# A change to a kernel

A Trainium2 kernel in raw Bass. Each change is traced through the code before it is run; then its result is given, and at the end why.

## The inputs

From the reference program:

~~~python
D_MODEL = 2048
BATCH = 1
SEQ = 256
DEPTH = 2
N_A_LAYERS = DEPTH // 2
N_B_LAYERS = DEPTH - N_A_LAYERS
MEM_LEN = 256
MEM_HEADS = 4
MEM_HEAD_DIM = 128
MEM_WIDTH = MEM_HEADS * MEM_HEAD_DIM
MIX_WIDTH = D_MODEL
POOL_WIDTH = MIX_WIDTH - MEM_WIDTH
POOL_WINDOWS = (2, 4, 8, 16)
N_POOL_GROUPS = len(POOL_WINDOWS)
POOL_GROUP = POOL_WIDTH // N_POOL_GROUPS
DIFF_HEAD_DIM = 64
DIFF_V_DIM = 2 * DIFF_HEAD_DIM
DIFF_HEADS = POOL_WIDTH // DIFF_V_DIM
DIFF_QK_WIDTH = DIFF_HEADS * DIFF_HEAD_DIM
DIFF_V_WIDTH = DIFF_HEADS * DIFF_V_DIM
KV_WIDTH = 2 * DIFF_QK_WIDTH + DIFF_V_WIDTH
ROPE_THETA = 500000.0
ROPE_DIM = DIFF_HEAD_DIM // 4
D_FF = 4 * D_MODEL
Q_BLOCK = 128
EPS = 1e-6
NEG_INF = -1e30
DEPTH_2 = 1
LRU_WIDTH = D_MODEL
LRU_BLOCKS = 16
LRU_BLOCK_DIM = LRU_WIDTH // LRU_BLOCKS
LRU_C = 8.0
CONV_WIDTH = 4
CONV_LEFT = 2
N_HEADS = 16
N_KV_HEADS = 4
HEAD_DIM = 128
GROUP = N_HEADS // N_KV_HEADS
ATTN_WIDTH = N_HEADS * HEAD_DIM
KV_WIDTH_2 = N_KV_HEADS * HEAD_DIM
def setup_inputs(seed=0):
    out = dict(first_inputs(seed))
    for name, value in second_inputs(seed + 1).items():
        if name != "x":
            out[name + "_2"] = value
    return out
def setup_inputs(seed=0):
    import zlib
    import numpy as np
    out = dict(_drawn_inputs(seed))
    spreads = {}
    factors = {'mix_norm': 5.922,
     'mem_norm': 8.0,
     'mem_q_norm': 8.0,
     'mem_k_norm': 8.0,
     'ffn_norm': 3.266,
     'kv_norm': 6.663,
     'k_norm': 8.0,
     'q_norm': 8.0,
     'subln_norm': 63.282,
     'norm_pre_w_2': 10.231,
     'conv_b_2': 16.898,
     'lru_b_r_2': 64.0,
     'lru_b_i_2': 64.0,
     'attn_sink_2': 200.0,
     'norm_post_w_2': 106.059}
    for name, (base, spread) in spreads.items():
        noise = np.random.default_rng([zlib.crc32(name.encode()), seed]).standard_normal(out[name].shape)
        drawn = base * np.exp(spread * noise) if base else spread * noise
        out[name] = __import__('jax').numpy.asarray(drawn.astype(out[name].dtype))
    for name, factor in factors.items():
        out[name] = (out[name] * factor).astype(out[name].dtype)
    return out
~~~

## The kernel

This version passes the check below. Parts that the changes do not touch are left out, as marked.

~~~python
import itertools
import math
from contextlib import ExitStack
import numpy as np
import concourse.bass as bass
from concourse import mybir
P = 128
TOK = 256
TB = TOK // P
D = 2048
NK = D // P
GW = 512
# ... lines 13 to 18 left out
MEMW = 512
MH, MD = 4, 128
POOLW = D - MEMW
# ... lines 22 to 24 left out
DH, DK, DV = 12, 64, 128
# ... lines 26 to 28 left out
H2, HD2, KVH2 = 16, 128, 4
ROPE2 = HD2 // 8
LB = 16
# ... lines 32 to 34 left out
UTW = TOK + 3
PCOL = {}
# ... lines 37 to 41 left out
    PCOL[_name] = _at
    _at += _n
NPAR = _at
RKN, RQN, RSINK, RLAM = 0, DK, 2 * DK, 2 * DK + H2
NROW = RLAM + 4 * DK
CID, CCAUS, CBAND = 0, P, P + 3 * P
CR1 = CBAND + 2 * TOK
CR2 = CR1 + 2 * TB * ROPE1
NCON = CR2 + 2 * TB * ROPE2
# ... lines 51 to 64 left out
def at(n):
    v = n.v if isinstance(n, N) else n
    assert not isinstance(v, int) or v > 0
    return v
# ... lines 69 to 74 left out
class Schedule:
# ... lines 76 to 82 left out
        self.turns = 0
        self.staged = 0
        self.halves = 0
        self.info = {}
# ... lines 87 to 91 left out
    def at(self, eng, slab, name, *args):
        self.steps[eng].setdefault(slab, []).append((name, args))
# ... lines 94 to 112 left out
    def tail(self, slab_pe, slab_split, source, dst, kt, gain=None, lent=None):
        t = self.tails
        self.tails += 1
        if lent is not None and lent != "sd":
            self.lent[lent + 2] = t + 1
        self.at("pe", slab_pe, "tail", t, source, lent)
        self.at("act", slab_split, "tail", t, dst, kt, gain, lent)
        self.at("dve", slab_split, "tail", t, dst, kt, gain, lent)
        return t
    def turned(self, slab_turn, slab_split, source, dst, kt, gain=None, room="u0"):
        t, n = self.tails, self.turns
        self.tails += 1
        self.turns += 1
        self.at("dve", slab_turn, "turn", t, source, room)
        self.at("pool", slab_turn, "shuffle", t, n, room)
# ... lines 128 to 133 stand in the diff
        for name, off in (("qk", 3), ("exp", 4), ("pt", 8), ("hi", 10)):
            self.at("act", p + off, "att_" + name, j)
        for name, off in (("smx", 4), ("prob", 5), ("o", 9), ("lo", 10)):
            self.at("dve", p + off, "att_" + name, j)
    def roomy(self, j, p):
        for name, off in (("in", 0), ("score", 1), ("pt", 5), ("pv", 7), ("ot", 9)):
            self.at("pe", p + off, "att_" + name, j)
        for name, off in (("qk", 3), ("exp", 5), ("pt", 8), ("hi", 11)):
            self.at("act", p + off, "att_" + name, j)
        for name, off in (("smx", 4), ("prob", 6), ("o", 10), ("lo", 12)):
            self.at("dve", p + off, "att_" + name, j)
    def pair(self, i, p, score, pt):
        for name, at in (("in", p), ("score", score), ("pt", pt)):
            self.at("pe", at, "dif_" + name, i)
        for name, at, *a in (("qk", p + 3), ("exp", score + 4, 0), ("exp", score + 5, 1), ("pt", pt + 3)):
            self.at("act", at, "dif_" + name, i, *a)
        for name, at, a in (("smx", score + 3, 0), ("smx", score + 4, 1), ("prob", score + 5, 0),
                            ("prob", score + 6, 1)):
# ... lines 152 to 163 left out
B2J = MEM1J + MH // 2
NJOB = B2J + H2 // 2
NPAIR = DH // 2
def plan():
    sc = Schedule()
    S = NSLAB
# ... lines 170 to 185 left out
    sc.groups[q].need[0] = [("tail_lo", sc.tails - 1)]
# ... lines 187 to 226 left out
        sc.groups[first].need[0] = [("tail_lo", sc.tails - 1)]
# ... lines 228 to 261 left out
        return sc.group(w, 0, col, 0, pieces=pieces, fold=fold)
# ... lines 263 to 266 left out
    mq = mixed("w_in1", POOLW, "mix1")
# ... lines 268 to 275 left out
    sc.info.update(mem=(g0, m0), v=(v0, v1, v2), pv=(None, v1, None))
    sc.groups[k0].need[0] = [("tail_lo", sc.tails - 1)]
# ... lines 278 to 315 left out
    sc.tail(w + 98, w + 102, ("sub", 1), 1, 4, "subln", lent="sd")
    sc.quad(2, w + 102)
    sc.norm(("sub", 2, None), w + 105, slabs(106, 106, 106))
    sc.tail(w + 105, w + 108, ("sub", 2), 1, 8, "subln", lent="sd")
    project_out(1, 1, 0, 4, need=[(0, ("att_lo", B2J)), (4, ("tail_lo", sc.tails - 2)),
                                  (8, ("tail_lo", sc.tails - 1)), (12, ("tail_lo", sc.tails))],
                woven=((6, 7), (0, 1), (2, 3), (4, 5)))
    sc.groups[v2 + 1].need[0].append(("dif_o", 2))
    ffn(1, 4, 0, 1, 5, "pre")
    qs = [sc.group("w_in_2", 0, 2 * D + GW * i, 0) for i in range(4)]
    sc.groups[qs[0]].need[0] = [("tail_lo", sc.tails - 1)]
    sc.groups[qs[0]].need[S - 2] = [("tail_lo", sc.tails)]
    sc.at("pool", S * (qs[0] + 1) + 6, "x_spill", sc.tails)
# ... lines 329 to 340 stand in the diff
        sc.at("pool", S * (g + 1) + 3, "gate_store", i, g)
        sc.halves += 1
    ul = [sc.group("w_in_2", 0, GW * i, 0) for i in range(4)]
# ... lines 344 to 361 stand in the diff
        sc.at("pool", S * (g + 1) + 3, "merge_store", i, g)
        sc.halves += 1
    sc.at("dve", S * ul[0] + 2, "lru_const")
    for n in range(LB):
        p = S * gl[2] + 5 * n + 3
# ... lines 367 to 375 left out
    for i in range(4):
        a = sc.group("w_proj_a_2", 0, GW * i, 2)
        b = sc.group("w_proj_b_2", 0, GW * i, 1)
        if i == 0:
            sc.groups[a].need[0] = [("lru_lo", LB - 2)]
            sc.groups[a].need[S - 1] = [("lru_lo", LB)]
            sc.groups[b].need[0] = [("att_lo", NJOB)]
# ... lines 383 to 394 left out
def build(nc, A, out):
    f32, f32r = mybir.dt.float32, mybir.dt.float32r
    ALU, ACT, AX = mybir.AluOpType, mybir.ActivationFunctionType, mybir.AxisListType
    sc = plan()
    S = NSLAB
    GALL = len(sc.groups)
    ctx = ExitStack()
    with ctx:
        place = {}
        def sb(name, cols, dt=f32):
            at = nc.sbuf_base
            place[name] = (at, at + 4 * cols)
            return ctx.enter_context(nc.sbuf_tensor(name, [P, cols], dt))
        def sem(name):
            return ctx.enter_context(nc.semaphore(name))
# ... lines 410 to 415 left out
        kv = sb("kv", TB * 2 * POOLW)
        mkv = sb("mkv", 4 * GW)
        stage_a, stage_b = sb("stage_a", TB * GW), sb("stage_b", TB * GW)
        qk = sb("qk", 4 * TOK)
        prob = sb("prob", 4 * TOK)
        ob = sb("ob", 4 * P)
        scan = sb("scan", 2 * TOK)
        const, par, row = sb("const", NCON), sb("par", NPAR), sb("row", NROW)
        small = sb("small", 178)
        rtmp = sb("rtmp", 4 * TB * 2 * MH * ROPE1)
# ... lines 426 to 432 left out
        poolm = kv[:, 0:8 * TOK]
        mem = kv[:, 8 * TOK:8 * TOK + TB * D]
        pw = kv[:, 8 * TOK:8 * TOK + 2 * PGT * PG]
        ut = kv[:, 0:LB * UTW]
        lw = kv[:, LB * UTW:LB * UTW + 2 * 4 * P]
        ga = kv[:, LB * UTW + 8 * P:LB * UTW + 8 * P + 4 * P]
        addend = kv[:, LB * UTW + 8 * P:LB * UTW + 8 * P + 2 * TOK]
# ... lines 440 to 446 stand in the diff
        ident = const[:, CID:CID + P]
        SS, RS = 0, 48
        sumsq = [small[:, SS + 8 * k:SS + 8 * k + 8] for k in range(6)]
        rstd = [small[:, RS + 2 * k:RS + 2 * k + 2] for k in range(6)]
# ... lines 451 to 462 left out
        sd = ctx.enter_context(nc.psum_tensor("sd", [P, 4 * TOK], f32))
        def gain_of(gain, kt):
            c = PCOL.get(gain, 0) + kt
            return head_gain if gain == "subln" else par[:, c:c + 1]
        def causal(t, r):
            return t[:, 2 * TOK * (r // 2) + P * (r % 2):][:, 0:P * (r % 2 + 1)]
        def pair_t(i):
            if i in (0, 2, 4):
                return two(stage_b, 2 * TOK)
            return two(qk, 2 * TOK) if i == 1 else tokens(u, POOLW, GW, D)
        def quad_bank(i):
            lent = sc.info["pv"][i]
            return tp if lent is None else acc[lent % 2]
        pair_score, pair_prob = (tp, sd), (prob, prob_b)
        def tail_bank(lent):
            if isinstance(lent, tuple):
                return rooms[lent[2]][1].rearrange("p (q n t) -> p n q t", q=4, t=32)
            if lent == "sd":
                return sd
            return tp if lent is None else acc[lent % 2]
        def in_blocks(t):
            return t.rearrange("p (n q t) -> p n q t", q=4, t=32)
        def query_scales(j):
            i = 48 + 8 * (j // (MH // 2))
# ... lines 487 to 489 left out
            return q[:, :, :, 2 * (i % 2) + hh]
        x_dram = nc.dram_tensor("x_spill", [P, TB * D], f32, kind="Internal").ap()
        ga_dram = nc.dram_tensor("gate_spill", [P, TB * D], f32, kind="Internal").ap()
        mg_dram = nc.dram_tensor("merge_spill", [P, 8 * TB * GW], f32, kind="Internal").ap()
# ... lines 494 to 500 stand in the diff
                 "norm_square", "norm_sum", "rope_gain", "hgain_in",
                 "mk_norm", "mk_tp", "mk_t", "mq_norm", "q_norm", "k_norm", "rope",
                 "pool_mix", "pool_mid", "pool_mm", "pool_hi", "pool_lo",
                 "conv_ok", "gates_pe", "gates_ok", "lru_sq", "lru_root", "lru_ok",
# ... lines 505 to 509 left out
                 "x_out", "x_again", "ga_out", "ga_in", "mg_out", "mg_in", "lw0_in", "lw1_in", "post_in",
                 "out_done")
        sm = {n: sem(n) for n in names}
# ... lines 513 to 577 left out
        def source_ready(eng, src):
# ... lines 579 to 593 left out
            elif kind == "staged":
                eng.wait_ge(sm["staged"], at(src[1] + 1))
# ... lines 596 to 609 left out
        def _(sp):
            def slab(g, s, w, row, col, k, pieces=None):
# ... lines 612 to 615 left out
                rows = (row + k).v
# ... lines 617 to 636 left out
            for kind, g, info in segments():
                if kind == "group":
                    for s in range(S):
                        if g == 0 and s < D // GW:
                            memory(s)
                        of, k, _, _ = sc.slab_of(g, s)
                        of = sc.groups[of]
# ... lines 644 to 657 left out
        def _(pool):
            dma = nc.gpsimd.dma_start
# ... lines 660 to 667 left out
            dma(poolm, A["poolm"]).then_inc(sm["pm_in"], 16)
            def pool_w(i):
                pool.wait_ge(sm["tail_tp"], 4)
                pool.wait_ge(sm["rstd_ok"], 1)
# ... lines 672 to 676 left out
            def mem_again(i, tails):
                if i < 2:
                    pool.wait_ge(sm["att_lo"], MEM1J)
                else:
                    pool.wait_ge(sm["tail_tp"], at(tails - 1))
# ... lines 682 to 684 left out
            def x_spill(tails):
                pool.wait_ge(sm["tail_tp"], at(tails))
                pool.wait_ge(sm["rstd_ok"], 6)
                dma(x_dram, x[:]).then_inc(sm["x_out"], 16)
            def gate_store(i, g):
                pool.wait_ge(*gout(g))
                dma(tokens(ga_dram, GW * i, GW, D), two(stage_b)).then_inc(sm["ga_out"], 16)
            def gate_load(j):
                pool.wait_ge(sm["ga_out"], 16 * (j // 2 + 1))
                if j:
                    pool.wait_ge(sm["att_o"], at(B2J + j))
                dma(ga.rearrange("p (b n) -> p b n", b=TB),
                    tokens(ga_dram, 2 * P * j, 2 * P, D)).then_inc(sm["ga_in"], 16)
            def merge_store(i, g):
                pool.wait_ge(*gout(g))
                dma(mg_dram[:, 2 * GW * i:2 * GW * (i + 1)], stage_b[:]).then_inc(sm["mg_out"], 16)
            def merge_load(i, a):
                pool.wait_ge(sm["mg_out"], 128)
                if i == 0:
                    pool.wait_ge(sm["att_lo"], NJOB)
# ... lines 705 to 707 left out
                dma(mkv[:, 0:2 * GW], mg_dram[:, 2 * GW * i:2 * GW * (i + 1)]).then_inc(sm["mg_in"], 16)
                dma(mkv[:, 2 * GW:4 * GW], mg_dram[:, 2 * GW * (i + 4):2 * GW * (i + 5)])\
                    .then_inc(sm["mg_in"], 16)
            def lru_w(n):
# ... lines 712 to 714 left out
                for k, w in enumerate(("lru_w_r_2", "lru_w_i_2")):
                    dma(dst[:, :, k, :], A[w][0, :, n].rearrange("d i j -> i d j"))\
                        .then_inc(sm[f"lw{n % 2}_in"], 16)
            def x_back(a):
                pool.wait_ge(mm, at(S * (a + 1)))
                pool.wait_ge(sm["x_out"], 16)
                dma(x[:], x_dram).then_inc(sm["x_again"], 16)
                dma(gpost, A["post"]).then_inc(sm["post_in"], 16)
            def shuffle(t, n, room):
# ... lines 724 to 730 stand in the diff
                            blocks[32 * q:32 * (q + 1), 256 * d:256 * (d + 1)]).then_inc(sm["shuffled"], 16)
            steps = dict(shuffle=shuffle, pool_w=pool_w, mem_again=mem_again, x_spill=x_spill, gate_store=gate_store,
                         gate_load=gate_load, merge_store=merge_store, merge_load=merge_load, lru_w=lru_w,
                         x_back=x_back)
            slabs = sorted(sc.steps["pool"])
            for g, info in list(sc.loops.items()) + [(GALL + 1, None)]:
                while slabs and slabs[0] < S * g:
                    for name, args in sc.steps["pool"][slabs.pop(0)]:
                        steps[name](*args)
                if info:
                    for c, k in itertools.product(range(NCHUNK - 1), range(3)):
                        shuffle(4 * c + info["tail0"] + k, 3 * c + info["turn0"] + k, "u0")
        @block.scalar
        def _(act):
            A_ = nc.scalar.activation
# ... lines 746 to 750 left out
            def hi(g, s, fold=None):
# ... lines 752 to 756 left out
                if fold is None:
                    A_(whi[:, c], raw[:, c], ACT.Copy).then_inc(w_hi, 1)
# ... lines 759 to 762 left out
            def acc_of(g):
                g = g if isinstance(g, N) else N(g)
                act.wait_ge(mm, at(sc.end(g.base) if g.reg is None else g * S + S))
                return acc[g.base % 2], out_of[g.base % 2]
            def scaled(g, k, dst):
                act.wait_ge(sm["rstd_ok"], at(k + 1))
# ... lines 769 to 785 left out
            def epi_store2(g, where, k, col):
                act.wait_ge(sm["rstd_ok"], at(k + 1))
                a, done = acc_of(g)
                for b in range(TB):
                    dst = u[:, D * b:D * b + 2 * QKW] if where == "u" else kv[:, 2 * POOLW * b:2 * POOLW * b + 2 * QKW]
                    dst = dst.rearrange("p (m c) -> p m c", m=2)[:, :, col:col + GW // 2]
                    ins = A_(dst, a[:, GW * b:GW * (b + 1)].rearrange("p (m c) -> p m c", m=2), ACT.Copy,
                             scale=rstd[k][:, b:b + 1])
                ins.then_inc(done, 1)
            def epi_relu2(g, k, q, tails=None):
                act.wait_ge(sm["rstd_ok"], at(k + 1))
                if at_least_one(q):
                    act.wait_ge(sm["staged"], at(q))
                a, done = acc_of(g)
                for b in range(TB):
                    ins = A_(stage_a[:, GW * b:GW * (b + 1)], a[:, GW * b:GW * (b + 1)], ACT.Relu,
                             scale=rstd[k][:, b:b + 1])
                ins.then_inc(done, 1)
            def epi_stage(g, tails):
                act.wait_ge(sm["tail_tp"], at(tails))
                act.wait_ge(sm["ga_out"], 64)
                scaled(g, 5, [stage_b[:, GW * b:GW * (b + 1)] for b in range(TB)])
            def epi_tanh(g, n, tails, stored, merged):
                act.wait_ge(sm["rstd_ok"], 6)
                act.wait_ge(*gout(g - 1))
                a, _ = acc_of(g)
                for b in range(TB):
                    ins = A_(stage_a[:, GW * b:GW * (b + 1)], a[:, GW * b:GW * (b + 1)], ACT.Tanh,
                             scale=half_rstd[:, b:b + 1])
                ins.then_inc(sm["stage_th"], 1)
# ... lines 816 to 821 left out
            def x_stat(k, i, g=None):
# ... lines 823 to 829 left out
                if 4 * k + i:
                    act.wait_ge(sm["x_stat"], 4 * k + i)
# ... lines 832 to 835 left out
                ins.then_inc(sm["x_stat"], 1)
            def norm_square(kind, i, g, n):
# ... lines 838 to 841 left out
                if n:
                    act.wait_ge(sm["norm_sum"], n)
# ... lines 844 to 847 left out
            def tail(t, dst, kt, gain, lent=None):
                t = t if isinstance(t, N) else N(t)
                tp = tail_bank(lent)
                if isinstance(lent, tuple) and dst == "gt":
                    act.wait_ge(sm["x_out"], 16)
                if isinstance(lent, tuple):
                    act.wait_ge(sm["shuffled"], at((lent[1] + 1) * 256))
                else:
                    act.wait_ge(sm["tail_tp"], at(t + 1))
                if isinstance(lent, tuple):
                    if dst == "ut":
                        for j in range(2):
                            o = ut_tiles(kt + j, 1)[:, 0].rearrange("p (b q t) -> p b q t", b=TB, q=4)
                            ins = A_(o, tp[:, TB * j:TB * (j + 1)], ACT.Copy)
                    elif dst == "gt":
                        ins = A_(in_blocks(gt[:, TOK * kt:TOK * (kt + 2)]), tp[:, 0:2 * TB], ACT.Copy)
                    elif gain is None:
                        ins = A_(in_blocks(sets[dst][0][:, TOK * kt:TOK * (kt + 4)]), tp, ACT.Copy)
                    else:
                        z = rooms[lent[2]][1].rearrange("p (q n c) -> p n q c", q=4, n=4)
                        for j in range(4):
                            ins = A_(z[:, j], z[:, j], ACT.Copy, scale=gain_of(gain, kt + j))
                        link(ins)
                        ins = A_(in_blocks(sets[dst][0][:, TOK * kt:TOK * (kt + 4)]), tp, ACT.Copy)
                elif dst == "ut":
                    ins = A_(ut_tiles(kt, 2), tp[:, 0:2 * TOK].rearrange("p (n t) -> p n t", n=2), ACT.Copy)
                elif dst == "gt":
                    act.wait_ge(sm["x_out"], 16)
                    ins = A_(gt[:, TOK * kt:TOK * (kt + 2)], tp[:, 0:2 * TOK], ACT.Copy)
                elif gain is None:
                    ins = A_(sets[dst][0][:, TOK * kt:TOK * (kt + 4)], tp[:], ACT.Copy)
                else:
                    for j in range(4):
                        ins = A_(sets[dst][0][:, TOK * (kt + j):TOK * (kt + j + 1)],
                                 tp[:, TOK * j:TOK * (j + 1)], ACT.Copy, scale=gain_of(gain, kt + j))
                ins.then_inc(sm["tail_hi"], 1)
            def mk_t(l):
                act.wait_ge(sm["mk_tp"], at(l + 1))
                A_(mkv[:, 0:4 * TOK], sd[:], ACT.Copy,
# ... lines 887 to 898 stand in the diff
                if j < B2J:
                    for r in range(4):
                        ins = A_(prob[:, TOK * r:TOK * (r + 1)], sd[:, TOK * r:TOK * (r + 1)], ACT.Exp,
                                 bias=nmx[:, r:r + 1], scale=query_scales(j)[:, r // 2, r % 2:r % 2 + 1],
                                 accum_out=den[:, r:r + 1])
                    ins.then_inc(sm["att_exp"], 1)
                    return
                A_(esink, esink, ACT.Exp)
                for r in range(4):
                    pr = prob[:, TOK * r:TOK * (r + 1)]
                    ins = A_(pr, pr, ACT.Exp, bias=nmx[:, r:r + 1], accum_out=den[:, r:r + 1])
                ins.then_inc(sm["att_exp"], 1)
            def att_pt(j):
                act.wait_ge(sm["att_pt"], at(j + 1))
                A_(qk[:], sd[:], ACT.Copy).then_inc(sm["att_ptc"], 1)
            def dif_qk(i):
# ... lines 915 to 917 left out
                for m in range(2):
                    c = slice(2 * TOK * m, 2 * TOK * (m + 1))
                    ins = A_(qk[:, c], sd[:, c], ACT.Copy, scale=hgain[:, m:m + 1])
# ... lines 921 to 929 left out
            def dif_pt(i):
                act.wait_ge(sm["dif_pt"], i + 1)
                A_(pair_t(i)[:, :, 0:3 * P], two(tp, 2 * TOK)[:, :, 0:3 * P], ACT.Copy).then_inc(sm["dif_ptc"], 1)
            def dif_out(i):
                act.wait_ge(sm["dif_pv"], i + 1)
                o = tokens(kv, 2 * QKW + GW * i, GW, 2 * POOLW)
                A_(o.rearrange("p b (h d) -> p h b d", d=DV),
                   quad_bank(i)[:].rearrange("p (h b d) -> p h b d", h=4, b=TB), ACT.Copy).then_inc(sm["dif_o"], 1)
            def att_dst(j):
                return NK - MH + 2 * (j % 2) if j < B2J else 2 * (j - B2J)
            def att_hi(j):
                act.wait_ge(sm["att_ot"], at(j + 1))
                kt = att_dst(j)
                A_(sets[1][0][:, TOK * kt:TOK * (kt + 2)], sd[:, 0:2 * TOK], ACT.Copy).then_inc(sm["att_hi"], 1)
            def pool_mid(i):
                act.wait_ge(sm["pool_mix"], at(i + 1))
                A_(qk[:, 0:PGT * TOK], sd[:, 0:PGT * TOK], ACT.Copy).then_inc(sm["pool_mid"], 1)
            def pool_hi(i):
                act.wait_ge(sm["pool_mm"], at(i + 1))
                for t in range(PGT):
                    kt = PGT * i + t
                    c = PCOL["pscale"] + kt
                    ins = A_(sets[1][0][:, TOK * kt:TOK * (kt + 1)], sd[:, TOK * t:TOK * (t + 1)], ACT.Copy,
                             scale=par[:, c:c + 1])
# ... lines 954 to 974 left out
            def root(n):
                act.wait_ge(sm["lru_sq"], n + 1)
                A_(addend, addend, ACT.Sqrt, scale=0.25).then_inc(sm["lru_root"], 1)
            def lru_hi(n):
                act.wait_ge(sm["lru_ok"], at(n + 1))
                A_(sets[2][0][:, TOK * n:TOK * (n + 1)], scan[:, 0:TOK], ACT.Copy).then_inc(sm["lru_hi"], 1)
            def lambda_exps():
                act.wait_ge(sm["lamx_ok"], 1)
                A_(lamv[:, 2:4], lamv[:, 0:2], ACT.Exp).then_inc(sm["lame_ok"], 1)
                A_(lruc[:, 6 * LB:8 * LB], lruc[:, 0:2 * LB], ACT.Exp, scale=-1.0).then_inc(sm["lexp_ok"], 1)
# ... lines 985 to 996 left out
            act.dma_start(ident, A["const"][:, CID:CID + P]).then_inc(sm["ident_in"], 16)
            act.dma_start(par[:], A["par"]).then_inc(sm["par_in"], 16)
# ... lines 999 to 1024 left out
        def _(dve):
# ... lines 1026 to 1031 left out
            def lo(g, s, fold=None):
# ... lines 1033 to 1041 left out
            def acc_of(g):
                g = g if isinstance(g, N) else N(g)
                dve.wait_ge(mm, at(sc.end(g.base) if g.reg is None else g * S + S))
# ... lines 1045 to 1063 left out
            def epi_relu2(g, k, q, tails):
                dve.wait_ge(*gout(g))
                dve.wait_ge(sm["tail_tp"], at(tails))
                V.tensor_tensor(stage_b[:], stage_a[:], stage_a[:], ALU.mult).then_inc(sm["staged"], 1)
            def stage_b_free(tails, stored, merged):
                dve.wait_ge(sm["tail_tp"], at(tails))
# ... lines 1070 to 1073 left out
            def epi_silu(g, n, tails, stored, merged):
                dve.wait_ge(sm["stage_th"], at(n + 1))
# ... lines 1076 to 1083 left out
            def epi_sigm(g, n, tails, stored, merged):
                dve.wait_ge(sm["stage_th"], at(n + 1))
                stage_b_free(tails, stored, merged)
                V.tensor_scalar(stage_b[:], stage_a[:], 0.5, 0.5, ALU.mult, ALU.add).then_inc(out_of[g % 2], 1)
            def epi_proj_a(g, i):
                dve.wait_ge(sm["mg_in"], at(32 * (i + 1)))
                a, done = acc_of(g)
                V.tensor_tensor(stage_a[:], a[:], mkv[:, 0:2 * GW], ALU.mult).then_inc(done, 1)
# ... lines 1092 to 1096 left out
            def x_rstd(k):
                dve.wait_ge(sm["x_stat"], at(4 * (k + 1)))
                link(V.tensor_reduce(rstd[k], sumsq[k].rearrange("p (b n) -> p b n", b=TB), AX.X, ALU.add))
                if k == 5:
                    link(rms(rstd[k], rstd[k], D, TB))
                    V.tensor_scalar(half_rstd, rstd[k], 0.5, None, ALU.mult).then_inc(sm["rstd_ok"], 1)
                else:
                    rms(rstd[k], rstd[k], D, TB).then_inc(sm["rstd_ok"], 1)
            def tail(t, dst, kt, gain, lent=None):
                t = t if isinstance(t, N) else N(t)
                tp = tail_bank(lent)
                dve.wait_ge(sm["tail_hi"], at(t + 1))
                if isinstance(lent, tuple) and dst == "ut":
                    for j in (2, 3):
                        o = ut_tiles(kt + j, 1)[:, 0].rearrange("p (b q t) -> p b q t", b=TB, q=4)
                        ins = V.tensor_copy(o, tp[:, TB * j:TB * (j + 1)])
                    ins.then_inc(sm["tail_lo"], 1)
                    return
                if isinstance(lent, tuple) and dst == "gt":
                    V.tensor_copy(in_blocks(gt[:, TOK * (kt + 2):TOK * (kt + 4)]), tp[:, 2 * TB:4 * TB])\
                        .then_inc(sm["tail_lo"], 1)
                    return
                if dst == "ut":
                    V.tensor_copy(ut_tiles(kt + 2, 2), tp[:, 2 * TOK:4 * TOK].rearrange("p (n t) -> p n t", n=2))\
                        .then_inc(sm["tail_lo"], 1)
                    return
                if dst == "gt":
                    V.tensor_copy(gt[:, TOK * (kt + 2):TOK * (kt + 4)], tp[:, 2 * TOK:4 * TOK])\
                        .then_inc(sm["tail_lo"], 1)
                    return
                h, l = sets[dst]
                if isinstance(lent, tuple):
                    c = slice(TOK * kt, TOK * (kt + 4))
                    ins = V.tensor_tensor(in_blocks(l[:, c]), tp, in_blocks(h[:, c]).bitcast(f32), ALU.subtract)
                elif gain is None:
                    c = slice(TOK * kt, TOK * (kt + 4))
                    ins = V.tensor_tensor(l[:, c], tp[:], h[:, c].bitcast(f32), ALU.subtract)
                else:
                    for j in range(4):
                        c = slice(TOK * (kt + j), TOK * (kt + j + 1))
                        ins = V.scalar_tensor_tensor(out=l[:, c], in0=tp[:, TOK * j:TOK * (j + 1)],
                                                     scalar=gain_of(gain, kt + j), in1=h[:, c].bitcast(f32),
                                                     op0=ALU.mult, op1=ALU.subtract)
# ... lines 1140 to 1151 stand in the diff
                    for _ in heads:
                        t = t.unsqueeze(1)
                    return t.broadcast_to([P] + heads + [width])
                if len(heads) == 2:
                    t = t.rearrange("p (m h) -> p m h", m=heads[0])
                return t.unsqueeze(len(heads) + 1).broadcast_to(list(like.shape))
            def norm_sum(kind, i, g, n):
                _, d, _, _ = headwise(kind, i)
                dve.wait_ge(sm["norm_square"], n + 1)
                V.tensor_reduce(nss[:, 0:TB * GW // d], stage_a[:].rearrange("p (n d) -> p n d", d=d), AX.X, ALU.add)\
                    .then_inc(sm["norm_sum"], 1)
                dve.wait_ge(sm["norm_sum"], n + 1)
            def norm_root(kind, i, g, n):
                _, d, _, told = headwise(kind, i)
                n = TB * GW // d
                to = inverse_roots(kind, i, n)
                link(rms(to, nss[:, 0:n], d, n))
                if kind == "q":
                    link(V.tensor_scalar(to, to, d ** -0.5, None, ALU.mult))
                elif kind == "mq":
                    V.tensor_scalar(to, to, d ** -0.5, None, ALU.mult).then_inc(told, 1)
                    dve.wait_ge(told, i + 1)
            def norm_scale(kind, i, g, n):
# ... lines 1175 to 1182 left out
            def norm_rope(kind, i, g, n):
                views, _, table, told = headwise(kind, i)
                g4 = rgain[:].rearrange("p (w k b n) -> p w k b n", w=2, k=4, b=TB)[:, table]
                rope(views, ROPE1, [[g4[:, k, b, :] for k in range(4)] for b in range(TB)]).then_inc(told, 1)
# ... lines 1187 to 1198 left out
            def rope(views, half, tables):
                heads = list(views[0].shape[1:-1])
# ... lines 1201 to 1217 left out
            def rope2(where, i, g):
                dve.wait_ge(*gout(g))
                if where == "u":
                    rows = [u[:, D * b + GW * i:D * b + GW * (i + 1)] for b in range(TB)]
                else:
                    rows = [mkv[:, GW * b:GW * (b + 1)] for b in range(TB)]
                cs = const[:, CR2:CR2 + 2 * TB * ROPE2].rearrange("p (k b n) -> p k b n", k=2, b=TB)
                rope([t.rearrange("p (h d) -> p h d", d=HD2) for t in rows], ROPE2,
                     [[cs[:, k, b, :] for k in (0, 1, 1, 0)] for b in range(TB)]).then_inc(sm["rope"], 1)
            def att_smx(j):
# ... lines 1228 to 1231 left out
                if j < B2J:
                    dve.wait_ge(sm["mq_norm"], j // (MH // 2) + 1)
# ... lines 1234 to 1294 left out
            def att_o(j):
# ... lines 1296 to 1302 left out
                if j >= B2J:
                    link(ins)
                    dve.wait_ge(sm["ga_in"], at(16 * (j - B2J + 1)))
# ... lines 1306 to 1310 left out
            def att_lo(j):
# ... lines 1312 to 1315 left out
                V.tensor_tensor(l[:, c], sd[:, 0:2 * TOK], h[:, c].bitcast(f32), ALU.subtract)\
                    .then_inc(sm["att_lo"], 1)
# ... lines 1318 to 1332 left out
            def conv(n):
                dve.wait_ge(sm["tail_hi"], at(sc.info["ut"] + n // 4 + 1))
                dve.wait_ge(sm["tail_lo"], sc.info["ut"] + n // 4 + 1)
# ... lines 1336 to 1400 left out
            def softplus(part):
# ... lines 1402 to 1421 left out
                V.tensor_scalar(lruc[:, 2 * w:3 * w], par[:, PCOL["br"]:PCOL["br"] + w], 0.5, None, ALU.mult)
                V.tensor_scalar(lruc[:, 3 * w:4 * w], par[:, PCOL["bi"]:PCOL["bi"] + w], 0.5, None, ALU.mult)\
# ... lines 1424 to 1429 left out
                a, done = acc_of(g)
                for b in range(TB):
                    ins = V.tensor_tensor(y[:, D * b + GW * i:D * b + GW * (i + 1)], a[:, GW * b:GW * (b + 1)],
                                          gpost[:, GW * i:GW * (i + 1)], ALU.mult)
                ins.then_inc(done, 1)
# ... lines 1435 to 1441 stand in the diff
                         pool_lo=pool_lo, lru_const=lru_const, conv=conv,
                         lru_square=lru_square, lru=lru, lru_lo=lru_lo,
                         epi_memk=None, epi_memv=None, epi_store=None, epi_store2=None, epi_last=epi_last)
            def run(slab):
                for name, args in sc.steps["dve"].get(slab, ()):
# ... lines 1447 to 1450 left out
            for kind, g, info in segments():
                if kind == "group":
                    for s in range(S):
                        lo(N(g), s, info.fold)
                        run(S * g + s)
                else:
                    with dve.Fori(0, NCHUNK - 1) as c:
                        cc = N(0, 1, c)
                        for k in range(8):
                            for s in range(S):
                                lo(cc * 8 + (g + k), s)
# ... lines 1462 to 1485 left out
        def _(pe):
            T = nc.tensor
            def slab(g, s, of, k, src, begins, ends):
                pe.wait_ge(w_lo, at(g * S + (s + 1)))
                a = acc[of.base % 2]
                if begins:
                    if of.base >= 2:
                        pe.wait_ge(out_of[of.base % 2], at(of.half()))
                    if of.reg is None and of.base in sc.lent:
                        pe.wait_ge(sm["tail_lo"], sc.lent[of.base])
# ... lines 1496 to 1507 left out
            def tail(t, src, lent=None):
                t = t if isinstance(t, N) else N(t)
                tp = tail_bank(lent)
                source_ready(pe, src)
                if lent == "sd":
                    pe.wait_ge(sm["dif_smx"], 2 * NPAIR)
                elif lent is not None:
                    pe.wait_ge(*gout(lent))
                if at_least_one(t):
                    pe.wait_ge(sm["tail_lo"], at(t))
                for j in range(4):
                    for b in range(TB):
                        o = TOK * j + P * b
                        ins = T.transpose(tp[:, o:o + P], source_tile(src, j, b), ident)
                ins.then_inc(sm["tail_tp"], 1)
            def mk_tp(l):
# ... lines 1524 to 1526 left out
                for h in range(MH):
                    for b in range(TB):
                        o = TOK * h + P * b
                        ins = T.transpose(sd[:, o:o + P], mkv[:, GW * b + MD * h:][:, 0:MD], ident)
                ins.then_inc(sm["mk_tp"], 1)
# ... lines 1532 to 1565 stand in the diff
                for o in range(8):
                    ins = T.transpose(sd[:, P * o:P * (o + 1)], prob[:, P * o:P * (o + 1)], ident)
                ins.then_inc(sm["att_pt"], 1)
            def att_pv(j):
                pe.wait_ge(sm["att_ptc"], at(j + 1))
                pe.wait_ge(*gout((sc.info["mem"][j // (MH // 2)] if j < B2J else sc.info["k2"]) + 1))
                for r in range(4):
                    for k in range(2):
                        if j < B2J:
                            c = 2 * GW + GW * k + MD * (2 * (j % 2) + r // 2)
                        else:
                            c = 2 * GW + GW * k + HD2 * ((j - B2J) // 2)
                        ins = T.matmul(sd[:, P * r:P * (r + 1)], qk[:, (2 * r + k) * P:(2 * r + k + 1) * P],
                                       mkv[:, c:c + P], start=k == 0, stop=k == 1)
                ins.then_inc(sm["att_pv"], 1)
            def dif_in(i):
                if i in (0, 2):
                    pe.wait_ge(sm["att_lo"], MEM1J + i)
# ... lines 1584 to 1596 left out
            def dif_score(i):
                pe.wait_ge(sm["dif_qk"], i + 1)
                if i == 0:
                    pe.wait_ge(sm["tail_lo"], sc.info["head_tail"])
# ... lines 1601 to 1604 left out
                for r in range(4):
                    kc = 4 * P + 2 * P * (r // 2)
                    for hh in range(2):
                        of = slice(DK * hh, DK * (hh + 1))
# ... lines 1609 to 1618 left out
            def dif_pv(i):
                pe.wait_ge(sm["dif_ptc"], 2 * i + 2)
                pe.wait_ge(*gout(sc.info["v"][i]))
                for h in range(4):
                    pt = pair_t(2 * i + h // 2)[:, h % 2]
# ... lines 1624 to 1635 left out
            def pool_mix(i, g):
                pe.wait_ge(sm["att_lo"], MEMJ + 2)
# ... lines 1638 to 1660 left out
            def gates(n):
# ... lines 1662 to 1664 left out
                pe.wait_ge(sm["att_lo"], NJOB)
# ... lines 1666 to 1681 left out
            for kind, g, info in segments():
                if kind == "group":
                    for s in range(S):
                        for name, count in info.need.get(s, ()):
                            pe.wait_ge(sm[name], at(count))
                        of, k, begins, ends = sc.slab_of(g, s)
                        slab(N(g), s, N(of), k, sc.groups[of].src, begins, ends)
                        run(S * g + s)
                else:
                    with pe.Fori(0, NCHUNK - 1) as c:
                        cc = N(0, 1, c)
                        for k, (w, r, col, src) in enumerate(loop_groups(info, cc)):
                            for s in range(S):
                                if k == 3 and s in (0, S - 4, S - 2):
                                    ready = info["tail0"] + {0: 2, S - 4: 3, S - 2: 4}[s]
                                    pe.wait_ge(sm["tail_lo"], at(cc * 4 + ready))
                                of = cc * 8 + (g + k)
# ... lines 1699 to 1724 left out
def packed(inputs):
# ... lines 1726 to 1729 left out
            "kv": tiles(inputs["kv_norm"]), "mem0": tiles(inputs["mem_norm"][0]),
# ... lines 1731 to 1738 left out
    par = np.concatenate([cols[n] for n in PCOL], axis=1)
# ... lines 1740 to 1742 left out
def kernel(**inputs):
# ... lines 1744 to 1747 left out
    par, row = packed(inputs)
# ... lines 1749 to 1761 left out
~~~

## The check

Each version is built for the chip and then run in the instruction-level simulator with its race detector on. The run must end, and the outputs must be finite and agree with the reference within bounds. A version can fail by a data race, a semaphore race, a deadlock, NaN or inf, wrong values, a read of memory that it has not written, or a refusal by the build. The simulator fills memory that was never written with NaN and refuses most reads of bytes that still belong to an earlier tile.

## Change 1, to the kernel above

~~~diff
--- before.py
+++ after.py
@@ -128,6 +128,19 @@
         self.at("act", slab_split, "tail", t, dst, kt, gain, ("turned", n, room))
         self.at("dve", slab_split, "tail", t, dst, kt, gain, ("turned", n, room))
         return t
+    def heads(self, slab_turn, source, room):
+        n = self.turns
+        self.turns += 1
+        self.at("dve", slab_turn, "turn_heads", n, source, room)
+        self.at("pool", slab_turn, "shuffle", None, n, room)
+        return n
+    def grouped(self, j, p):
+        for name, off in (("score", 1), ("pt", 5), ("pv", 6), ("ot", 7)):
+            self.at("pe", p + off, "att_" + name, j)
+        for name, off in (("exp", 4), ("pt", 8), ("hi", 10)):
+            self.at("act", p + off, "att_" + name, j)
+        for name, off in (("smx", 4), ("prob", 5), ("o", 9), ("lo", 10)):
+            self.at("dve", p + off, "att_" + name, j)
     def attention(self, j, p):
         for name, off in (("in", 0), ("score", 1), ("pt", 5), ("pv", 6), ("ot", 7)):
             self.at("pe", p + off, "att_" + name, j)
@@ -329,12 +342,14 @@
     for i, g in enumerate(qs):
         sc.epilogue(g, "store", "u", 5, GW * i, late=True)
         sc.at("dve", S * (g + 1) + 4, "rope2", "u", i, g)
+        sc.info["queries", i] = sc.heads(S * (g + 1) + 5, ("queries", i), f"q{i}")
     k = sc.group("w_in_2", 0, 3 * D, 0)
     v = sc.group("w_in_2", 0, 3 * D + GW, 0)
     sc.epilogue(k, "store", "k2", 5, 0, late=True)
     sc.epilogue(v, "store", "v2", 5, 0, late=True)
     sc.at("dve", S * (k + 1) + 4, "rope2", "k2", 0, k)
     sc.info["k2"] = k
+    sc.info["keys"] = sc.heads(S * (k + 1) + 5, ("keys", 0), "k")
     ga = [sc.group("w_in_2", 0, 3 * D + 2 * GW + GW * i, 0) for i in range(4)]
     for i, g in enumerate(ga):
         sc.epilogue(g, "silu", sc.halves, sc.tails, i, 0, late=True)
@@ -344,18 +359,15 @@
     sc.info["ut"] = sc.tails
     for i, g in enumerate(ul):
         sc.epilogue(g, "stage", sc.tails, late=True)
-        sc.turned(S * (g + 1) + 4, S * (g + 1) + 12, ("out", g), "ut", 4 * i, room="x")
+        sc.turned(S * (g + 1) + 4, S * (g + 1) + 12, ("out", g), "ut", 4 * i, room="u0")
     gl = [sc.group("w_in_2", 0, D + GW * i, 0) for i in range(4)]
     for i, g in enumerate(gl):
         sc.epilogue(g, "silu", sc.halves, sc.tails, 4, 0, late=True)
-        if i < 3:
-            sc.turned(S * (g + 1) + 4, S * (g + 1) + 12, ("out", g), "gt", 4 * i, room="x")
-        else:
-            sc.tail(S * (g + 1) + 4, S * (g + 1) + 7, ("out", g), "gt", 4 * i)
+        sc.turned(S * (g + 1) + 4, S * (g + 1) + 12, ("out", g), "gt", 4 * i, room="u0")
         sc.halves += 1
     for j in range(H2 // 2):
         sc.at("pool", S * (ga[1] + j) + 3, "gate_load", j)
-        sc.attention(B2J + j, S * (ga[1] + j) + 4)
+        sc.grouped(B2J + j, S * (ga[1] + j) + 4)
     ml = [sc.group("w_in_2", 0, 4 * D + 2 * GW + GW * i, 0) for i in range(8)]
     for i, g in enumerate(ml):
         sc.epilogue(g, "sigm", sc.halves, sc.tails, 4, i, late=True)
@@ -440,7 +452,9 @@
         w = TB * GW
         rooms = {"u0": (u[:, 0:w], u[:, w:2 * w]), "u1": (u[:, 2 * w:3 * w], u[:, 3 * w:4 * w]),
                  "values": (kv[:, 2 * w:3 * w], kv[:, 5 * w:6 * w]), "kv": (kv[:, 4 * w:5 * w], kv[:, 5 * w:6 * w]),
-                 "x": (x[:, 2 * w:3 * w], x[:, 3 * w:4 * w])}
+                 "k": (kv[:, 0:w], mkv[:, 0:w])}
+        for i in range(4):
+            rooms[f"q{i}"] = kv[:, 0:w], x[:, w * i:w * (i + 1)]
         gt = x
         y = kv[:, 0:TB * D]
         gpost = u[:, 0:D]
@@ -494,7 +508,7 @@
         ld = [sem(f"slab_loaded{i}") for i in range(RAW)]
         w_hi, w_lo, mm = sem("w_hi"), sem("w_lo"), sem("slab_multiplied")
         out_of = [sem("group_out0"), sem("group_out1")]
-        names = ("tail_tp", "tail_hi", "tail_lo", "shuffled", "staged", "x_stat", "rstd_ok", "stage_th",
+        names = ("tail_tp", "tail_hi", "tail_lo", "shuffled", "heads_tp", "staged", "x_stat", "rstd_ok", "stage_th",
                  "att_in", "att_qk", "att_score", "att_smx", "att_exp", "att_prob", "att_pt", "att_ptc",
                  "att_pv", "att_o", "att_ot", "att_hi", "att_lo", "dif_in", "dif_qk", "dif_score",
                  "dif_smx", "dif_exp", "dif_prob", "dif_pt", "dif_ptc", "dif_pv", "dif_o",
@@ -724,7 +738,11 @@
                 blocks, turned = rooms[room]
                 if n:
                     pool.wait_ge(sm["shuffled"], 256 * n)
-                pool.wait_ge(sm["tail_tp"], at(t + 1))
+                if t is None:
+                    pool.wait_ge(sm["x_out"], 16)
+                    pool.wait_ge(sm["heads_tp"], n - sc.info["queries", 0] + 1)
+                else:
+                    pool.wait_ge(sm["tail_tp"], at(t + 1))
                 for q in range(4):
                     for d in range(4):
                         dma(turned[32 * d:32 * (d + 1), 256 * q:256 * (q + 1)],
@@ -887,12 +905,8 @@
                    scale=par[:, PCOL[f"mk{l}"]:PCOL[f"mk{l}"] + 1]).then_inc(sm["mk_t"], 1)
             def att_qk(j):
                 act.wait_ge(sm["att_in"], at(j + 1))
-                if j < B2J:
-                    c = PCOL[f"mq{j // (MH // 2)}"]
-                    ins = A_(qk[:, 0:2 * TOK], sd[:, 0:2 * TOK], ACT.Copy, scale=par[:, c:c + 1])
-                else:
-                    ins = A_(qk[:, 0:3 * TOK], sd[:, 0:3 * TOK], ACT.Copy)
-                ins.then_inc(sm["att_qk"], 1)
+                c = PCOL[f"mq{j // (MH // 2)}"]
+                A_(qk[:, 0:2 * TOK], sd[:, 0:2 * TOK], ACT.Copy, scale=par[:, c:c + 1]).then_inc(sm["att_qk"], 1)
             def att_exp(j):
                 act.wait_ge(sm["att_smx"], at(j + 1))
                 _, nmx, den, _ = stats[0]
@@ -1140,12 +1154,20 @@
                 ins.then_inc(sm["tail_lo"], 1)
             def turn(t, source, room):
                 source_ready(dve, source)
-                if room == "x":
-                    dve.wait_ge(sm["x_out"], 16)
                 for b in range(TB):
                     o = rooms[room][0].rearrange("p (d m b t) -> p b m d t", d=4, m=4, b=TB)[:, b]
                     ins = V.transpose(o, source_rows(source, b).rearrange("p (m d t) -> p m d t", m=4, d=4))
                 ins.then_inc(sm["tail_tp"], 1)
+            def turn_heads(n, source, room):
+                if n > sc.info["queries", 0]:
+                    dve.wait_ge(sm["shuffled"], 256 * n)
+                kind, i = source
+                dve.wait_ge(sm["rope"], 5 if kind == "keys" else i + 1)
+                for b in range(TB):
+                    rows = mkv[:, GW * b:GW * (b + 1)] if kind == "keys" else u[:, D * b + GW * i:D * b + GW * (i + 1)]
+                    o = rooms[room][0].rearrange("p (d m b t) -> p b m d t", d=4, m=4, b=TB)[:, b]
+                    ins = V.transpose(o, rows.rearrange("p (m d t) -> p m d t", m=4, d=4))
+                ins.then_inc(sm["heads_tp"], 1)
             def per_head(t, like, width):
                 heads = list(like.shape[1:-1])
                 if width:
@@ -1435,7 +1457,7 @@
             steps = dict(lambda_sums=lambda_sums, lambda_done=lambda_done, softplus=softplus,
                          epi_add=epi_add, epi_relu2=epi_relu2, epi_stage=None, epi_silu=epi_silu,
                          epi_sigm=epi_sigm, epi_proj_a=epi_proj_a, epi_proj_b=epi_proj_b, x_rstd=x_rstd,
-                         tail=tail, turn=turn, norm_sum=norm_sum, norm_root=norm_root, norm_scale=norm_scale,
+                         tail=tail, turn=turn, turn_heads=turn_heads, norm_sum=norm_sum, norm_root=norm_root, norm_scale=norm_scale,
                          norm_rope=norm_rope, rope_gains=rope_gains,
                          rope2=rope2, att_smx=att_smx, att_prob=att_prob, att_o=att_o, att_lo=att_lo,
                          dif_smx=dif_smx, dif_prob=dif_prob,
@@ -1532,34 +1554,32 @@
             def att_in(j):
                 if j:
                     pe.wait_ge(sm["att_lo"], at(j))
-                if j < B2J:
-                    l = j // (MH // 2)
-                    pe.wait_ge(sm["mk_t"], at(l + 1))
-                    pe.wait_ge(sm["mq_norm"], at(l + 1))
-                    for h in range(2):
-                        for b in range(TB):
-                            c = D * b + POOLW + MD * (2 * (j % 2) + h)
-                            ins = T.transpose(sd[:, (2 * h + b) * P:(2 * h + b + 1) * P], u[:, c:c + MD], ident)
-                else:
-                    i = j - B2J
-                    pe.wait_ge(sm["rope"], 5)
-                    for h in range(2):
-                        for b in range(TB):
-                            c = D * b + HD2 * (2 * i + h)
-                            T.transpose(sd[:, (2 * h + b) * P:(2 * h + b + 1) * P], u[:, c:c + HD2], ident)
+                l = j // (MH // 2)
+                pe.wait_ge(sm["mk_t"], at(l + 1))
+                pe.wait_ge(sm["mq_norm"], at(l + 1))
+                for h in range(2):
                     for b in range(TB):
-                        c = GW * b + HD2 * (i // 2)
-                        ins = T.transpose(sd[:, (4 + b) * P:(5 + b) * P], mkv[:, c:c + HD2], ident)
+                        c = D * b + POOLW + MD * (2 * (j % 2) + h)
+                        ins = T.transpose(sd[:, (2 * h + b) * P:(2 * h + b + 1) * P], u[:, c:c + MD], ident)
                 ins.then_inc(sm["att_in"], 1)
+            def turned_head(room, m):
+                return rooms[room][1].rearrange("p (q m b t) -> p m b q t", q=4, m=4, b=TB)[:, m]
             def att_score(j):
-                pe.wait_ge(sm["att_qk"], at(j + 1))
+                i = j - B2J
+                if i < 0:
+                    pe.wait_ge(sm["att_qk"], at(j + 1))
+                else:
+                    pe.wait_ge(sm["att_lo"], at(j))
+                    pe.wait_ge(sm["shuffled"], 256 * (sc.info["queries", i // 2] + 1))
+                    pe.wait_ge(sm["shuffled"], 256 * (sc.info["keys"] + 1))
                 for r in range(4):
-                    if j < B2J:
+                    if i < 0:
                         kt = (2 * (j % 2) + r // 2) * TOK
-                        k = mkv[:, kt:kt + TOK]
+                        q, k = qk[:, P * r:P * (r + 1)], mkv[:, kt:kt + TOK]
                     else:
-                        k = qk[:, 4 * P:6 * P]
-                    ins = T.matmul(sd[:, TOK * r:TOK * (r + 1)], qk[:, P * r:P * (r + 1)], k, start=True, stop=True)
+                        q = turned_head(f"q{i // 2}", 2 * (i % 2) + r // 2)[:, r % 2]
+                        k = turned_head("k", i // 2)
+                    ins = T.matmul(sd[:, TOK * r:TOK * (r + 1)], q, k, start=True, stop=True)
                 ins.then_inc(sm["att_score"], 1)
             def att_pt(j):
                 pe.wait_ge(sm["att_prob"], at(j + 1))
~~~

### Trace

1. The hunks in order.
 - `Schedule`: adds `heads` (a DVE step `turn_heads`, a Pool step `shuffle` with `t` None, one more turn number) and `grouped` (attention without `att_in` and `att_qk`).
 - `plan`, first hunk: four `heads` at slab S*(g+1)+5 for the query groups and one for `k`; rooms `q0` to `q3` and `k`.
 - `plan`, second hunk: `ut` and `gt` turns move to room `u0`, the fourth `gt` becomes a turn, and jobs use `grouped`.
 - `rooms`: `x` is dropped. `k` is (kv[:, 0:w], mkv[:, 0:w]); `q{i}` is (kv[:, 0:w], x[:, w*i:w*(i+1)]), w = 1024.
 - Names: semaphore `heads_tp`.
 - `shuffle` (Pool): for `t` None, waits on `x_out` and `heads_tp`.
 - `att_qk` (ACT): only the memory branch remains.
 - DVE: `turn` loses its `x_out` wait; `turn_heads` is new, also in the steps table.
 - PE: `att_in` loses the second branch; `att_score` reads turned rooms for i >= 0.

2. Turn numbers. `heads` takes n = `self.turns` and adds one. With n0 the number of query 0, the queries are n0..n0+3 and the keys n0+4, as nothing printed between them calls `turned`. `pool.wait_ge(sm["heads_tp"], n - sc.info["queries", 0] + 1)` asks for 1, 2, 3, 4, 5. `turn_heads` adds 1 each time, all on DVE, so the counts match. Each shuffle issues 16 DMAs of 16, which is 256, and waits `256 * n` beforehand, so shuffles do not overlap. This closes.

3. Source of the head turns. For i = 0, `turn_heads` waits `rope` >= 1, and the k turn waits 5. `rope2` increments once per query group and then once for the keys. Its slab is S*(g+1)+4, the turn is at +5, both on DVE. The wait covers the same-engine read after write, which the Trainium skill's VectorE page says the DRAIN does not cover. Reading u or mkv is ordered.

4. Reuse of kv[:, 0:w] as the block buffer. For n > n0 the DVE waits `shuffled` >= 256*n, so shuffle n-1 has landed before turn n rewrites the buffer. For n0 there is no such wait, but the rope wait puts it after query group 0. The layer-1 readers of kv sit in left-out lines, so that ordering is not fully visible. The verdict does not need it.

5. Does the x room hold live data when queries arrive? x is the residual and must be spilled to `x_dram` first. The new wait `pool.wait_ge(sm["x_out"], 16)` is there for that. Question: who raises `x_out`, and when? The printed producer is `dma(x_dram, x[:]).then_inc(sm["x_out"], 16)` in `x_spill`, a Pool step. `dma = nc.gpsimd.dma_start`, so the Pool stream issues it too. The other printed uses, in `x_back` and in ACT's `tail`, are waits.

6. Slab numbers of the two steps. The spill is scheduled by `sc.at("pool", S * (qs[0] + 1) + 6, "x_spill", sc.tails)`, which the diff leaves as it was. The first `heads` call runs with i = 0 and g = qs[0] at `S * (g + 1) + 5`, and `heads` passes that slab unchanged: `self.at("pool", slab_turn, "shuffle", None, n, room)`. So the shuffle of query 0 sits at S*(qs[0]+1)+5 and the spill at S*(qs[0]+1)+6.

7. How the Pool stream orders them. `slabs = sorted(sc.steps["pool"])`, and the loop pops from the front: `for name, args in sc.steps["pool"][slabs.pop(0)]: steps[name](*args)`. Slab +5 comes out before +6, whatever order `plan` called them in. The emitted Pool stream is:
 - wait `shuffled` >= 256*n0;
 - wait `x_out` >= 16;
 - wait `heads_tp` >= 1;
 - 16 shuffle DMAs;
 - then, in slab +6, wait `tail_tp`, wait `rstd_ok` >= 6, and the DMA that raises `x_out`.
 The loop over `sc.loops` does not swap two adjacent slabs: each bound S*g only decides how far the sorted list is drained.

8. Can the wait pass by other means? `x_out` starts at zero and no printed line other than the spill increments it. One spill gives 16, which is what `x_back` and the `gt` tail ask for. The Pool stream executes its waits in program order, so a wait in front of the DMA that satisfies it holds that DMA back for ever. This is a cycle of one engine with itself and does not depend on timing.

9. What the others do then. DVE performs `turn_heads` for query 0, raising `heads_tp` to 1. For query 1 it waits `shuffled` >= 256*(n0+1), which needs the shuffle of query 0 that Pool never issues. DVE stops; its `lo` work on weight slabs stops with it, and PE waits on `w_lo`. No engine can release Pool.

10. PE operands, briefly. `turned_head(...)` gives views over q, m, b, t. With m and b fixed, q is [P, 4, 32], 128 stationary columns; k is [P, 2, 4, 32], 256 moving columns against sd[:, TOK*r:TOK*(r+1)]. Counts match, and the data are f32 in SBUF. Four heads of 256 columns fill the 1024 of a room. Partition comes from dim 0 alone. Whether the builder takes a stationary operand with two free dims is not shown by any printed matmul; it is a small risk.

11. `att_score` for i >= 0 waits `att_lo` >= j before overwriting sd, replacing the wait that went with `att_in`, and `shuffled` for the query room and the keys. Dropping `att_in` and `att_qk` increments for these jobs removes their printed waiters too. Values in mkv[:, 2*GW:4*GW] lie beyond `k`'s mkv[:, 0:1024], so the key shuffle does not touch them.

12. The `gt` writes into x come after the query reads: job 7 is at S*gl[0]+4, and its scores precede the DVE's `att_smx`, which comes before the first `gt` turn at S*(gl[0]+1)+4 in DVE's order. ACT's copy waits on that turn's shuffle. This place closes as far as the printed lines go.

13. Weighing. The space is unchanged, the turned shapes match those of `turn`, and the semaphore counts agree. One fault is certain on every schedule: Pool waits for `x_out` one slab before the step on the same queue that raises it. The residual doubts, the operand form and the kv history, are only possible. The forecast is that the run hangs around the first query group of the second block, with Pool stuck on `x_out` and DVE on `shuffled`.

Verdict before the run: it deadlocks (chance of passing: 3 in 100).

### Result

The version was refused by the build.

~~~text
AssertionError: matmul: the stationary operand (lhsT) lowers to [[4096, 128], [256, 4], [1, 32]], which must be a [K, M] pattern with exactly one free dimension (got 3 dims including the partition dim); slice or rearrange lhsT so its free dims merge (the compiler back end: "RHS AP can only have one free dimension")
  line 1507, in build: @block.tensor
  line 1709, in _: run(S * g + s)
  line 1699, in run: steps[name](*args)
  line 1582, in att_score: ins = T.matmul(sd[:, TOK * r:TOK * (r + 1)], q, k, start=True, stop=True)
~~~

## Trying a fix

The build refuses the query operand of `att_score`. `shuffle` puts token block `q` at column `256 * q`, so a room is ordered (q m b t). Fixing m and b leaves four runs of 32 columns, 256 apart: the message's [256, 4], [1, 32]; [4096, 128] is the partition dim of x. The change's `turned_head` brought this in; step 10 only called it a small risk.

Head rooms need order (m b q t), 128 adjacent columns per head and token block. The shuffle already moves every block, so storing that order there needs no copy; tail rooms keep theirs. The keys become one run too.

The refusal hides the wait that steps 5 to 9 found: slab +5 waits `x_out`, raised only at +6. The spill must come first.

~~~diff
--- before.py
+++ after.py
@@ -339,5 +339,5 @@
     sc.groups[qs[0]].need[0] = [("tail_lo", sc.tails - 1)]
     sc.groups[qs[0]].need[S - 2] = [("tail_lo", sc.tails)]
-    sc.at("pool", S * (qs[0] + 1) + 6, "x_spill", sc.tails)
+    sc.at("pool", S * (qs[0] + 1) + 5, "x_spill", sc.tails)
     for i, g in enumerate(qs):
         sc.epilogue(g, "store", "u", 5, GW * i, late=True)
@@ -746,6 +746,10 @@
                 for q in range(4):
                     for d in range(4):
-                        dma(turned[32 * d:32 * (d + 1), 256 * q:256 * (q + 1)],
-                            blocks[32 * q:32 * (q + 1), 256 * d:256 * (d + 1)]).then_inc(sm["shuffled"], 16)
+                        into = turned[32 * d:32 * (d + 1), 256 * q:256 * (q + 1)]
+                        block = blocks[32 * q:32 * (q + 1), 256 * d:256 * (d + 1)]
+                        if t is None:
+                            into = turned[32 * d:32 * (d + 1), :].rearrange("p (g q t) -> p q g t", q=4, t=32)[:, q]
+                            block = block.rearrange("p (g t) -> p g t", t=32)
+                        dma(into, block).then_inc(sm["shuffled"], 16)
             steps = dict(shuffle=shuffle, pool_w=pool_w, mem_again=mem_again, x_spill=x_spill, gate_store=gate_store,
                          gate_load=gate_load, merge_store=merge_store, merge_load=merge_load, lru_w=lru_w,
@@ -1564,5 +1568,5 @@
                 ins.then_inc(sm["att_in"], 1)
             def turned_head(room, m):
-                return rooms[room][1].rearrange("p (q m b t) -> p m b q t", q=4, m=4, b=TB)[:, m]
+                return rooms[room][1][:, TOK * m:TOK * (m + 1)]
             def att_score(j):
                 i = j - B2J
@@ -1578,5 +1582,5 @@
                         q, k = qk[:, P * r:P * (r + 1)], mkv[:, kt:kt + TOK]
                     else:
-                        q = turned_head(f"q{i // 2}", 2 * (i % 2) + r // 2)[:, r % 2]
+                        q = turned_head(f"q{i // 2}", 2 * (i % 2) + r // 2)[:, P * (r % 2):P * (r % 2 + 1)]
                         k = turned_head("k", i // 2)
                     ins = T.matmul(sd[:, TOK * r:TOK * (r + 1)], q, k, start=True, stop=True)
~~~

Each query is now 128 adjacent columns and each key 256, in token order. The spill shares slab +5 and is appended before the first `heads` call, so it is issued before the wait on `x_out`. DMA counts and room sizes stay. The DMAs of one shuffle now write interleaved columns of the same partitions, but no common bytes, as the two DMAs of `lru_w` do. The left-out readers of kv and u remain the main risk; passing is likelier than not. Chance of passing: 70 in 100.

The patched version failed with a data race.

~~~text
RaceCondition: Single-core race (core 0)
WRITE(set2_lo_51) without proper synchronization with prior op WRITE(u) which is DVE instruction #1985, but this WRITE is only synchronized with DVE instructions through #1982.
Prior Instruction I-10551 : DVE StreamTranspose wait:S[group_out0]>=54 out=[dt.float32@u_set:[[4096, 128], [64, 4], [256, 4], [1, 32]]] in=[dt.float32@stage_b_set:[[1024, 128], [1, 512]]] 
Current Instruction I-10554 : DVE TensorTensor wait:S[lru_hi]>=1 out=[dt.float32r@set2_lo_51_set:[[4096, 128], [1, 256]]] in=[dt.float32@scan_set:[[512, 128], [1, 256]], dt.float32@set2_hi_50_set:[[4096, 128], [1, 256]]] op=AluOpType.subtract  update:S[lru_lo]++1
~~~

### A second try, on top of the first

The first fault is gone: the build passes and the run is far beyond the queries. Another fault of the change, hidden until now, shows.

I-10551 reads `stage_b` and writes blocks into u[:, 0:w]: a `turn`, by its place likely that of `gl[2]`. I-10554 is `lru_lo(0)`, waiting `lru_hi` >= 1; set2_lo shares bytes with u. That wait does not cover the turn: DVE is known only through #1982, and the turn is #1985. The change's room "u0" for "gt" set this off. A wait would not do: the turn of `gl[3]` would likely overwrite low parts already stored.

The blocks need space that the LRU reaches only after the last gate tail. Room "u1", columns 2048 to 4095, likely holds tiles 8 to 15. The "ut" turns end before `gl[2]` and may stay.

~~~diff
--- before.py
+++ after.py
@@ -364,5 +364,5 @@
     for i, g in enumerate(gl):
         sc.epilogue(g, "silu", sc.halves, sc.tails, 4, 0, late=True)
-        sc.turned(S * (g + 1) + 4, S * (g + 1) + 12, ("out", g), "gt", 4 * i, room="u0")
+        sc.turned(S * (g + 1) + 4, S * (g + 1) + 12, ("out", g), "gt", 4 * i, room="u1")
         sc.halves += 1
     for j in range(H2 // 2):
~~~

With 8 slabs a group, likely here, the last gate tail stands at S*gl[2]+28, while `lru_lo(8)` falls near +52, with five slabs a tile. Its wait on `lru_hi` then covers the turns and ACT's copies, and those waited for the shuffles. The query rows in u are read before `ul`, so "u1" is free. The risk is the exact place of set2_lo and any left-out user of the upper half of u; the odds are good. Chance of passing: 80 in 100.

The patched version passed the check.

The runs confirm that the operand now builds and that the gate turns in "u1" clear the reported race; no chip ran the patched version. It cures the faults. The earlier spill was not tested alone; moving the head shuffles behind it would also do. The gate turns give up "u0", and head shuffles write runs of 32 columns instead of 256. The place of set2_lo and the slab count in the second try rest on left-out lines.

## Why change 1 failed

The build's rule decides: a matmul's stationary operand is a [K, M] pattern with exactly one free dimension. Before the change, `qk[:, P * r:P * (r + 1)]` met it, since the PE transpose and ACT's copy left each query head in adjacent columns.

The race has its own rule: a lent room must stay clear of other writers until its last use is ordered before them. Room "x" and the plain fourth tail kept the gate turns out of u.

On a chip. The build refuses this version, so no program exists and nothing reaches a chip.

The trace in hindsight. Step 10 counted columns, "q is [P, 4, 32], 128 stationary columns", and left the operand form as "a small risk". A matching count says nothing about whether two free dims merge. Step 13 then called the form "only possible" and forecast a hang; for this version the forecast and the verdict are wrong, because the build refuses it before any engine can wait. Both printed matmuls with visible stationary operands, in the old `att_score` and in `att_pv`, take adjacent columns of `qk`, which was the sign to settle the form first.

The self-wait of steps 5 to 8 stands by the code, though no run showed it alone: the refusal came first, and the first patch already put the spill ahead.

Step 13 also lists "The space is unchanged" as a point in favour. The total may be, but the gate turns moved from x to u, and no step asked what else writes u while `gl` runs. The race after the first try came from there.

To carry over. When a change feeds a matmul's stationary operand from a rearranged view, write out the strides of its free dims and check that they merge into one. Settle that build rule before ranking any fault that needs the program to run. When a change moves a buffer to another room, list who else writes or reads those bytes during the new use.
